# A change to a kernel

A Trainium2 kernel in Tile. Each change is traced through the code before it is run; then its result is given, and at the end why.

## The inputs

From the reference program:

~~~python
D_MODEL = 1024
BATCH = 1
SEQ = 1024
DEPTH = 2
GROUP_WIDTH = D_MODEL // 2
D_MIX = 3 * GROUP_WIDTH
BLOCK = 128
RMS_EPS = 1e-6
NEG_INF = -1e30
MLA_HEADS = 8
MLA_NOPE_DIM = 64
MLA_ROPE_DIM = 32
MLA_QK_DIM = MLA_NOPE_DIM + MLA_ROPE_DIM
MLA_V_DIM = 64
MLA_Q_LORA = 256
MLA_KV_LORA = 128
ROPE_THETA = 10000.0
CONV_DIM = GROUP_WIDTH
CONV_WIDTH = 3
SWA_HEADS = 8
SWA_KV_HEADS = 2
SWA_GROUP = SWA_HEADS // SWA_KV_HEADS
SWA_HEAD_DIM = 64
SWA_WINDOW = 128
IN_SPLITS = (
    MLA_Q_LORA, MLA_KV_LORA, MLA_ROPE_DIM, GROUP_WIDTH,
    CONV_DIM, CONV_DIM, CONV_DIM, GROUP_WIDTH,
    SWA_HEADS * SWA_HEAD_DIM, SWA_KV_HEADS * SWA_HEAD_DIM,
    SWA_KV_HEADS * SWA_HEAD_DIM, GROUP_WIDTH,
)
IN_COLS = sum(IN_SPLITS)
kernel_name = "hymba_mla_shortconv_swa_hybrid"
_drawn_inputs = setup_inputs
def setup_inputs(seed: int = 0) -> dict:
    key = jax.random.key(seed)
    ks = jax.random.split(key, 14)
    f32 = jnp.float32
    def nrm(k, shape, scale):
        return jax.random.normal(k, shape, f32) * scale
    def gain(k, n):
        return 1.0 + 0.02 * jax.random.normal(k, (DEPTH, n), f32)
    return {
        "x": jax.random.normal(ks[0], (BATCH, SEQ, D_MODEL), f32),
        "norm_g": gain(ks[1], D_MODEL),
        "w_in": nrm(ks[2], (DEPTH, D_MODEL, IN_COLS), D_MODEL ** -0.5),
        "mla_q_a_norm": gain(ks[3], MLA_Q_LORA),
        "mla_w_qb": nrm(ks[4], (DEPTH, MLA_Q_LORA, MLA_HEADS * MLA_QK_DIM), MLA_Q_LORA ** -0.5),
        "mla_kv_a_norm": gain(ks[5], MLA_KV_LORA),
        "mla_w_kvb": nrm(ks[6], (DEPTH, MLA_KV_LORA, MLA_HEADS * (MLA_NOPE_DIM + MLA_V_DIM)), MLA_KV_LORA ** -0.5),
        "mla_q_norm": gain(ks[7], MLA_QK_DIM),
        "mla_k_norm": gain(ks[8], MLA_QK_DIM),
        "conv_w": nrm(ks[9], (DEPTH, CONV_WIDTH, CONV_DIM), CONV_WIDTH ** -0.5),
        "swa_q_norm": gain(ks[10], SWA_HEAD_DIM),
        "swa_k_norm": gain(ks[11], SWA_HEAD_DIM),
        "swa_sinks": nrm(ks[12], (DEPTH, SWA_HEADS), 0.5),
        "w_out": nrm(ks[13], (DEPTH, D_MIX, D_MODEL), D_MIX ** -0.5),
    }
def setup_inputs(seed=0):
    import zlib
    import numpy as np
    out = dict(_drawn_inputs(seed))
    spreads = {}
    factors = {'norm_g': 2.693,
     'mla_q_a_norm': 8.0,
     'mla_kv_a_norm': 8.0,
     'mla_q_norm': 8.0,
     'mla_k_norm': 8.0,
     'swa_q_norm': 8.0,
     'swa_k_norm': 8.0,
     'swa_sinks': 200.0}
    for name, (base, spread) in spreads.items():
        noise = np.random.default_rng([zlib.crc32(name.encode()), seed]).standard_normal(out[name].shape)
        drawn = base * np.exp(spread * noise) if base else spread * noise
        out[name] = __import__('jax').numpy.asarray(drawn.astype(out[name].dtype))
    for name, factor in factors.items():
        out[name] = (out[name] * factor).astype(out[name].dtype)
    return out
~~~

## The kernel

This version passes the check below. Parts that the changes do not touch are left out, as marked.

~~~python
from contextlib import ExitStack, nullcontext
import numpy as np
import concourse.bass as bass
import concourse.tile as tile
from concourse import mybir
from concourse._compat import with_exitstack
from concourse.masks import make_identity
F32 = mybir.dt.float32
FR = mybir.dt.float32r
BF16 = mybir.dt.bfloat16
AF = mybir.ActivationFunctionType
ALU = mybir.AluOpType
AX = mybir.AxisListType
PSUM = bass.MemoryType.PSUM
DRAM = bass.MemoryType.DRAM
P = 128
S = 1024
D = 1024
NT = S // P
EPS = 1e-6
NEG = -1e30
QL, KL, RD = 256, 128, 32
GW = 512
H = 8
ND, VD, QK = 64, 64, 96
HALF = RD // 2
O_QL = 0
O_KL = QL
O_KR = QL + KL
O_GM = O_KR + RD
O_CH = O_GM + GW
O_CB = O_CH + GW
O_CC = O_CB + GW
O_GC = O_CC + GW
O_SQ = O_GC + GW
O_SK = O_SQ + GW
O_SV = O_SK + 128
O_GS = O_SV + 128
WMAX = 320
NG = 91
X_BEFORE, X_ALONE, X_FREE = 1, 7, 2
# ... lines 42 to 51 stand in the diff
A_QS, A_KS = [1, 2, 4, 7], [0, 1, 2, 3]
A_QQ = [6, 7, 8, 9, 12, 12, 10, 11]
A_WL0, A_WL1, A_P4 = 0, 7, 7
def f32(ap):
    return ap.bitcast(F32)
@with_exitstack
def trunk(ctx, tc, x, norm_g, w_in, w_qb, w_kvb, w_out, c_gain, c_rope, c_idb, c_ali, out):
# ... lines 59 to 61 left out
    def phase_pool(name, bufs=1):
        cm = tc.tile_pool(name=name, bufs=bufs, reuse_waits="tile")
# ... lines 64 to 66 left out
    const = ctx.enter_context(tc.tile_pool(name="const", bufs=1))
    small = ctx.enter_context(tc.tile_pool(name="small", bufs=3))
    wp = ctx.enter_context(tc.tile_pool(name="wp", bufs=8))
    big = ctx.enter_context(tc.tile_pool(name="big", bufs=8))
    dram = ctx.enter_context(tc.tile_pool(name="dram", bufs=1, space=DRAM))
    pp = {}
    def psum_plan(n_s, n_t, n_g):
        if pp:
            close(pp["cm"])
        pp["cm"] = tc.tile_pool(name=f"ps{n_s}", bufs=2, space=PSUM, reuse_waits="tile")
        pp["pool"] = pp["cm"].__enter__()
        pp["n"] = n_s, n_t, n_g
    psum_plan(1, 3, 3)
    def a16(name, dt):
        return big.tile([P, 4096], dt, name=name, tag="A16")
    def ps_s():
        return pp["pool"].tile([P, 1024], F32, name="ps_s", tag="S", bufs=pp["n"][0])
    def ps_t():
        return pp["pool"].tile([P, 512], F32, name="ps_t", tag="T", bufs=pp["n"][1])
# ... lines 86 to 93 stand in the diff
    v.memset(half, -0.5)
    gains = const.tile([P, depth, NG], F32, name="gains")
    def load_gains():
        nc.sync.dma_start(out=gains, in_=c_gain)
        v.tensor_scalar(out=sqg, in0=sqg, scalar1=0.125, scalar2=None, op0=ALU.mult)
# ... lines 99 to 103 left out
    skg = gains[:, :, 6]
    snk = gains[:, :, 7:15]
    cw = gains[:, :, 15:27].rearrange("p l (j k) -> p l j k", k=3)
    qrg = gains[:, :, 27:59].rearrange("p l (a h) -> p l a h", a=2)
    krg = gains[:, :, 59:91].rearrange("p l (a h) -> p l a h", a=2)
# ... lines 109 to 115 stand in the diff
    def w_dma(dst, src):
        last = marks.get("raw")
        with tc.issue_after(last.ins) if last else nullcontext():
            marks["raw"] = nc.sync.dma_start(out=dst, in_=src)
    def w_raw(n):
# ... lines 121 to 127 stand in the diff
        def piece(k):
            raw = w_raw(st * W)
            hi, lo = w_pair(st * W)
            off = 0
            for p in parts:
# ... lines 133 to 139 stand in the diff
                w[k + i] = hi[:, i * W:(i + 1) * W], lo[:, i * W:(i + 1) * W]
        ps_ = [lambda k=k: piece(k) for k in range(0, K, st)]
        if later is None:
            for f in ps_:
                f()
        else:
            later += ps_
        return w
    def mm3(o, pairs):
        n = len(pairs)
        for i, (lh, ll, rh, rl) in enumerate(pairs):
            pe.matmul(o, lhsT=lh, rhs=rh, start=(i == 0), stop=False)
            pe.matmul(o, lhsT=lh, rhs=rl, start=False, stop=False)
            pe.matmul(o, lhsT=ll, rhs=rh, start=False, stop=(i == n - 1))
    def rsqrt(name, ss, w, scale, eps):
        g.tensor_scalar(out=ss, in0=ss, scalar1=scale, scalar2=eps, op0=ALU.mult, op1=ALU.add)
# ... lines 156 to 158 left out
    def norm_rows(x1, gb, h):
# ... lines 160 to 162 left out
        v.scalar_tensor_tensor(out=h, in0=x1, scalar=r, in1=gb, op0=ALU.mult, op1=ALU.mult)
    def trans_rows(h, t, xT):
# ... lines 165 to 168 left out
        hf, c = t // 4, (t % 4) * P
        if hf not in xT:
            xT[hf] = tuple(a16(n, FR).rearrange("p (k q) -> p k q", k=8) for n in ("xh", "xl"))
        xh, xl = xT[hf]
        s.copy(out=xh[:, :, c:c + P], in_=tv)
        v.tensor_tensor(out=xl[:, :, c:c + P], in0=tv, in1=f32(xh[:, :, c:c + P]), op=ALU.subtract)
    xT = {}
    hx = a16("hx", F32).rearrange("p (b d) -> p b d", b=4)
    x0 = a16("x0", F32).rearrange("p (b d) -> p b d", b=4)
# ... lines 178 to 183 left out
    for hf in range(2):
# ... lines 185 to 187 left out
    def x_step(t):
        if t + 1 < NT:
            load_x0(t + 1)
        if t < NT:
            norm_rows(x0[:, t % 4], hx[:, 3], hx[:, t % 3])
        if t:
            trans_rows(hx[:, (t - 1) % 3], t - 1, xT)
    pending = [lambda t=t: x_step(t) for t in range(NT + 1)]
    for l in range(depth):
        win = w_in[l].rearrange("(k p) c -> p k c", p=P)
# ... lines 198 to 200 left out
        def xblk(t):
            (xh, xl), c = xT[t // 4], (t % 4) * P
            return [(xh[:, k, c:c + P], xl[:, k, c:c + P]) for k in range(8)]
        def group_mm(t, w, W):
            o = ps_g()[:, :W]
            mm3(o, [(a, b, *w[k]) for k, (a, b) in enumerate(xblk(t))])
            return o
        def chan_mm(w, c, hf):
            o = ps_g()
            mm3(o, [(w[k][0][:, c:c + P], w[k][1][:, c:c + P], xT[hf][0][:, k], xT[hf][1][:, k]) for k in range(8)])
            return o
        latf = a16("lat", F32)
        lat = latf[:, :NT * 384].rearrange("p (t c) -> p t c", t=NT)
        kr = latf[:, NT * 384:NT * 416].rearrange("p (t c) -> p t c", t=NT)
        sy = a16("sy", FR)
        vst = sy[:, 0:2048].rearrange("p (t a b d) -> p t a b d", t=NT, a=2, b=2)
        pts = sy[:, 2048:4096].rearrange("p (b a q) -> p b a q", b=2, a=2)
        def latent(o, n, dst):
# ... lines 219 to 221 left out
            v.tensor_scalar(out=dst, in0=o[:, :n], scalar1=r, scalar2=None, op0=ALU.mult)
        def unit_b(t, w):
            o = group_mm(t, w, 256)
            latent(o, KL, lat[:, t, QL:])
            ov = o[:, KL:256].rearrange("p (a d) -> p a d", a=2)
            s.copy(out=vst[:, t, :, 0, :], in_=ov)
            v.tensor_tensor(out=vst[:, t, :, 1, :], in0=ov, in1=f32(vst[:, t, :, 0, :]), op=ALU.subtract)
        def unit_a(t, w):
            o = group_mm(t, w, QL + RD)
            latent(o, QL, lat[:, t, :QL])
            s.copy(out=kr[:, t, :], in_=o[:, QL:])
        def load_c(kv):
            return load_w([win[:, :, O_SQ + kv * 256:O_SQ + kv * 256 + 256],
                           win[:, :, O_SK + kv * 64:O_SK + kv * 64 + 64]], 8, eng=(v, g) if kv == 1 else g)
        uc_cm = tc.tile_pool(name=f"uc{l}", bufs=2, reuse_waits="tile", side="right")
        uc = uc_cm.__enter__()
        p1_cm, p1 = phase_pool(f"p1{l}")
# ... lines 239 to 244 stand in the diff
        v.memset(f32(kst[:, :, 0:P]), 0.0)
        wq, wprob = {}, {}
        def swa_a(kv, t, w):
            o = group_mm(t, w, WMAX)
            qn = p1.tile([P, 5, 2, 64], F32, name="qn", tag="qn", bufs=2)
# ... lines 250 to 252 left out
            v.tensor_reduce(out=ss, in_=sq.rearrange("p (h d) -> p h d", h=5), axis=AX.X, op=ALU.add)
            r = rsqrt("sr", ss, 5, 1.0 / 64, EPS)
            v.tensor_tensor(
# ... lines 256 to 258 left out
                op=ALU.mult)
            wq[kv, t] = qn.rearrange("p h o d -> p (h o d)")
        def swa_b(kv, t):
            qf = wq.pop((kv, t))
# ... lines 263 to 271 left out
            v.scalar_tensor_tensor(out=kl, in0=tk[:, 0:P], scalar=skg[:, l:l + 1],
                                   in1=f32(kh), op0=ALU.mult, op1=ALU.subtract)
            s.mul(qs, tq, sqg[:, l:l + 1])
            v.scalar_tensor_tensor(out=qs[64:128], in0=tq[64:128], scalar=sqg[64:128, l:l + 1],
                                   in1=f32(qs[64:128]), op0=ALU.mult, op1=ALU.subtract)
# ... lines 277 to 282 left out
            pr = p1.tile([P, 4, 256], F32, name="pr", tag="pr", bufs=2)
            k0 = 0 if t else P
            sk4 = snk[:, l, kv * 4:kv * 4 + 4]
# ... lines 286 to 289 left out
            for h in range(4):
                so = sc[:, h * 256:(h + 1) * 256]
                v.tensor_tensor_reduce(out=so[:, k0:], in0=so[:, k0:], in1=ali[:, kv * 4 + h, k0:], scale=1.0,
                                       scalar=sk4[:, h:h + 1], op0=ALU.add, op1=ALU.max, accum_out=m[:, h:h + 1])
            v.tensor_scalar(out=nm, in0=m, scalar1=-1.0, scalar2=None, op0=ALU.mult)
            v.tensor_tensor(out=es, in0=sk4, in1=m, op=ALU.subtract)
# ... lines 296 to 298 left out
            marks["exp"] = s.activation(out=es, in_=es, func=AF.Exp)
            v.tensor_tensor(out=ls, in0=ls, in1=es, op=ALU.add)
            v.reciprocal(out=ri, in_=ls)
            for h in range(4):
                g.tensor_scalar(out=pr[:, h, k0:], in0=pr[:, h, k0:], scalar1=ri[:, h:h + 1], scalar2=1.0,
                                op0=ALU.mult, op1=ALU.mult)
            wprob[kv, t] = pr
        def swa_d(kv, t):
            pr = wprob.pop((kv, t))
            blks = (0, 1) if t else (1,)
            for blk in blks:
# ... lines 310 to 312 left out
                s.copy(out=pts[:, blk, 0], in_=tp)
                v.tensor_tensor(out=pts[:, blk, 1], in0=tp, in1=f32(pts[:, blk, 0]), op=ALU.subtract)
        def swa_e(kv, t):
            blks = (0, 1) if t else (1,)
            av = ps_g()
            for blk in blks:
                vs = vst[:, t - 1 + blk, kv].rearrange("p b d -> p (b d)")
                for a in range(2):
                    pe.matmul(av, lhsT=vs, rhs=pts[:, blk, a], start=(blk == blks[0] and a == 0),
                              stop=(blk == 1 and a == 1))
            tmp = p1.tile([P, 2, P], F32, name="otmp", tag="otmp", bufs=2)
            a4 = av.rearrange("p (k e q) -> p k e q", k=2, e=2)
            s.copy(out=tmp[0:64], in_=a4[64:128, :, 0, :])
# ... lines 326 to 361 stand in the diff
        W = {"b": load_w([win[:, :, O_KL:O_KL + KL], win[:, :, O_SV:O_SV + 128]], 8, eng=(v, g))}
        if l == 0:
            load_gains()
        W[0] = load_c(0)
# ... lines 366 to 414 stand in the diff
        if l == 0:
            for k in range(X_ALONE):
                pending.pop(0)()
                if k >= X_FREE:
                    fill(1)
        fill(nf[0])
        for i in range(len(steps) + 2):
            cur, prv, old = (steps[k] if 0 <= k < len(steps) else None for k in (i, i - 1, i - 2))
            for op in P1_ORDER:
                if op == "b" and prv:
                    swa_b(*prv)
                if op == "a" and cur:
                    swa_a(*cur, W[cur[0]])
                if op == "d" and old:
                    swa_d(*old)
                if op == "e" and old:
                    swa_e(*old)
                if op == "f":
# ... lines 433 to 462 stand in the diff
                    r = cp.tile([P, 4, P], F32, name="a12", tag="a12", bufs=1)
                else:
                    r = w_raw(512).rearrange("p (k c) -> p k c", k=4)
                c = (c1, c2)[i]
                w_dma(r, win[:, 4 * j:4 * j + 4, c:c + P])
                return r
            out = {}
            def split(n, a, e):
                h, lo = (t.rearrange("p (k c) -> p k c", k=4) for t in w_pair(512))
                s.copy(out=h, in_=a)
                e.tensor_tensor(out=lo, in0=a, in1=f32(h), op=ALU.subtract)
                out[n] = h, lo
            a11, a21, a22, a12 = raw(0, 0), raw(1, 0), raw(1, 1), raw(0, 1)
            t = cp.tile([P, 4, P], F32, name="asum", tag="asum", bufs=1)
            v.tensor_tensor(out=t, in0=a21, in1=a22, op=ALU.add)
            split(1, a11, g)
            split(5, t, g)
            v.tensor_tensor(out=a21, in0=a11, in1=a21, op=ALU.subtract)
            v.tensor_tensor(out=t, in0=t, in1=a11, op=ALU.subtract)
            split(6, t, v)
            split(7, a21, v)
            split(2, a12, g)
            v.tensor_tensor(out=t, in0=a12, in1=t, op=ALU.subtract)
# ... lines 486 to 492 stand in the diff
                (ah, al), (bh, bl) = w[n], qx[n]
                for k in range(4):
                    for i, (a, b) in enumerate(((ah, bh), (ah, bl), (al, bh))):
                        pe.matmul(o, lhsT=a[:, k], rhs=b[:, k], start=(first and k == 0 and i == 0),
                                  stop=(k == 3 and i == 2), skip_group_check=True)
            a, b, c = ps_c()
            product(a, 1, True)
            s1 = st()
            s.copy(out=s1, in_=a)
            if first:
                product(c, 5, True)
                product(a, 2, False)
# ... lines 505 to 526 stand in the diff
            s.activation(out=r, in_=o if a is None else r, func=AF.Silu)
            return r
        def group_u(j, w=None):
# ... lines 530 to 596 stand in the diff
        at_cm, at = phase_pool(f"at{l}")
        xq = {}
        def load_x(qd, hf):
            xq[qd, hf] = at.tile([P, 4, 256], F32, name="xr", tag="pt", bufs=3)
            cs = slice(qd * 256, qd * 256 + 256)
            nc.sync.dma_start(out=xq[qd, hf], in_=xin[hf * 512:hf * 512 + 512, cs].rearrange("(t p) c -> p t c", p=P))
        def unit_o(qd, t, w):
# ... lines 604 to 610 stand in the diff
                cs = slice(qd * 256, qd * 256 + 256)
                nc.sync.dma_start(out=x1p[hf * 512:hf * 512 + 512, cs].rearrange("(t p) c -> p t c", p=P), in_=xr)
        def load_o(qd):
            return load_w([wout[:, 4:12, qd * 256:qd * 256 + 256]], 8)
        wo = load_o(0)
        lhf, llf = a16("lh", FR), a16("ll", FR)
# ... lines 617 to 619 left out
        def lat_t(k, hf):
            gn = kag[:, l:l + 1] if k == 2 else qag[:, l, k:k + 1]
            tp = ps_t()
            for c in range(4):
                pe.transpose(tp[:, c * P:(c + 1) * P], lat[:, hf * 4 + c, k * P:(k + 1) * P], idn)
            dst = slice(hf * 512, hf * 512 + 512)
            s.mul(lh[:, k, dst], tp, gn)
            v.scalar_tensor_tensor(out=ll[:, k, dst], in0=tp, scalar=gn, in1=f32(lh[:, k, dst]),
                                   op0=ALU.mult, op1=ALU.subtract)
        krr = at.tile([P, NT, 2, HALF], F32, name="krr", tag="krr")
        krs = at.tile([P, NT], F32, name="krs", tag="krs")
        idb = at.tile([P, 2 * P], BF16, name="idb", tag="idb")
        nc.sync.dma_start(out=idb, in_=c_idb)
        def rope_k():
            t1 = at.tile([P, S], F32, name="rt", tag="pt", bufs=3)
            t2 = at.tile([P, S], F32, name="rab", tag="pt", bufs=3)
            cs = t1[:, 0:256].rearrange("p (t i h) -> p t i h", t=NT, i=2)
            nc.sync.dma_start(out=cs, in_=c_rope.rearrange("(t p) a h -> p t a h", p=P))
            kt = t1[:, 256:768].rearrange("p (t i a h) -> p t i a h", t=NT, i=2, a=2)
            rope_tab(kt, cs, krg, g)
            ab = t2[:, 0:512].rearrange("p (i t a h) -> p i t a h", i=2, t=NT, a=2)
            rotate(krr, kr.rearrange("p t (a h) -> p t a h", a=2), kt[:, :, 0], kt[:, :, 1], ab[:, 0], ab[:, 1])
            ksq = t2[:, 512:768].rearrange("p (t d) -> p t d", t=NT)
            s.activation(out=ksq, in_=kr, func=AF.Square)
            v.tensor_reduce(out=krs, in_=ksq, axis=AX.X, op=ALU.add)
            v.tensor_scalar(out=krs, in0=krs, scalar1=QK * EPS, scalar2=None, op0=ALU.add)
        def rope_tab(tab, cs, gain, eng):
            for i in range(2):
                for hh in range(2):
                    eng.tensor_tensor(out=tab[:, :, i, hh, :], in0=cs[:, :, i],
                                    in1=gain[:, l:l + 1, hh, :].broadcast_to([P, NT, HALF]), op=ALU.mult)
        def rotate(out4, in4, cos4, sin4, a, b, e1=g, e2=g):
            e1.tensor_tensor(out=a, in0=in4, in1=cos4, op=ALU.mult)
            e1.tensor_tensor(out=b, in0=in4, in1=sin4, op=ALU.mult)
            e2.tensor_tensor(out=out4[:, :, 0], in0=a[:, :, 0], in1=b[:, :, 1], op=ALU.subtract)
            e2.tensor_tensor(out=out4[:, :, 1], in0=a[:, :, 1], in1=b[:, :, 0], op=ALU.add)
        def at_alloc():
            A = {"pr": None}
            f = a16("qst", F32)
            A["q"] = f[:, :3072].rearrange("p (t h d) -> p t h d", t=NT, h=4)
            A["qt"] = f[:, 3072:3584].rearrange("p (t i a h) -> p t i a h", t=NT, i=2, a=2)
            A["cs"] = f[:, 3584:3840].rearrange("p (t i h) -> p t i h", t=NT, i=2)
            A["sc"] = f[:, 3968:4096].rearrange("p (s g t h) -> p s g t h", s=2, g=2, t=NT)
# ... lines 663 to 665 left out
            A["vs"] = a16("vs", FR).rearrange("p (r t h b d) -> p r t h b d", r=2, t=NT, h=2, b=2)
# ... lines 667 to 669 left out
        def split_piece(hi, lo, a, n, src, eng):
            raw = w_raw(n)
            w_dma(raw, src)
            v.tensor_copy(hi[:, a:a + n], raw)
            eng.tensor_tensor(out=lo[:, a:a + n], in0=raw, in1=f32(hi[:, a:a + n]), op=ALU.subtract)
        def load_w0():
            for a, n, src in ((0, 256, w_kvb[l][:, 0:256]), (256, 384, wq_r[:, 0, 0:384]), (640, 384, wq_r[:, 1, 0:384])):
                split_piece(*w0, a, n, src, v)
        def load_w1():
            w1 = {}
            for key, n, src in ((0, 256, w_kvb[l][:, 256:512]), (1, 512, w_kvb[l][:, 512:1024]),
                                ("q0", 384, wq_r[:, 0, 384:768]), ("q1", 384, wq_r[:, 1, 384:768])):
                w1[key] = w_pair(n)
                split_piece(*w1[key], 0, n, src, g)
            w1[1], w1[2] = [w[:, 0:256] for w in w1[1]], [w[:, 256:512] for w in w1[1]]
            return w1
        def k1(hp, j):
            if hp not in kts:
                kts[hp] = a16("kt", FR).rearrange("p (b h q) -> p b h q", b=2, h=2)
            wk = w1[hp - 1] if hp else [w[:, 0:256] for w in w0]
            o = ps_g()
            for e in range(2):
                ts = slice((2 * j + e) * P, (2 * j + e + 1) * P)
                mm3(o[:, e * 256:(e + 1) * 256], [(lh[:, 2, ts], ll[:, 2, ts], *wk)])
            o4 = o.rearrange("p (t h d) -> p t h d", t=2, h=2)
            sq = at.tile([P, 4 * QK], F32, name="asq", tag="asq", bufs=1)[:, :256].rearrange("p (t h d) -> p t h d", t=2, h=2)
            s.activation(out=sq, in_=o4[:, :, :, 0:ND], func=AF.Square)
            ss = small.tile([P, 2, 2], F32, name="ass")
            v.tensor_reduce(out=ss, in_=sq, axis=AX.X, op=ALU.add)
# ... lines 699 to 714 left out
        def k2(hp, j):
# ... lines 716 to 720 left out
            t2 = tp.rearrange("p (h q) -> p h q", h=2)
# ... lines 722 to 755 left out
        def unit_rows(hp, j, h):
            kt, prs = kts[hp], []
            if j < 2 and (j == 0 or not ctr[1] or A["pr"] is None):
                def raw():
# ... lines 760 to 770 left out
            for e in range(2):
# ... lines 772 to 777 left out
                for c0 in range(0, n, 512):
                    w = min(512, n - c0)
                    kk = slice(c0, c0 + w)
                    for ai, (a, b) in enumerate(((qh, 0), (qh, 1), (ql, 0))):
# ... lines 782 to 797 left out
                g.tensor_scalar(out=pr[:, :n], in0=pr[:, :n], scalar1=ri, scalar2=1.0, op0=ALU.mult, op1=ALU.mult)
                prs.append(pr)
                yield hp, j, h, prs
        def unit_keys(hp, j, h, prs):
            av = ps_g()[:, :256]
            for bb in range(j + 1):
                last = bb == j
                tp = ps_t()
                pt = at.tile([P, 2, 512], FR, name="pt", tag="pt", bufs=3)
                if not last:
# ... lines 808 to 817 left out
                s.copy(out=pt[:, 0, lo_c:], in_=tp[:, lo_c:])
                v.tensor_tensor(out=pt[:, 1, lo_c:], in0=tp[:, lo_c:], in1=f32(pt[:, 0, lo_c:]), op=ALU.subtract)
                for bi, (blk, q) in enumerate(order):
                    vb = A["vs"][:, hp % 2, blk, h].rearrange("p b d -> p (b d)")
                    for a in range(2):
                        q0 = P if last and q == 0 else 0
                        pe.matmul(av[:, q0:], lhsT=vb, rhs=pt[:, a, q * 256 + q0:(q + 1) * 256],
                                  start=(bb == 0 and bi == 0 and a == 0), stop=(last and bi == 1 and a == 1))
            rr, ro = slice(h * 64, h * 64 + 64), slice(64 - h * 64, 128 - h * 64)
            tmp = at.tile([P, 256], F32, name="atmp", tag="kn", bufs=4)
            s.copy(out=tmp[rr], in_=av[ro])
            v.tensor_tensor(out=tmp[rr], in0=av[rr], in1=tmp[rr], op=ALU.add)
            yv = gm[rr, hp, j * 256:(j + 1) * 256]
            g.tensor_tensor(out=yv, in0=yv, in1=tmp[rr], op=ALU.mult)
        p4 = {}
        def p4_setup():
            f = a16("p4", F32).rearrange("p (b d) -> p b d", b=4)
# ... lines 835 to 840 left out
        def p4_mm(t):
            rs = slice(t * P, (t + 1) * P)
            x1 = p4["x"][:, t % 2]
            if t + 1 < NT:
                p4_load(t + 1)
            yb = at.tile([P, 2, 4, P], FR, name="yb", tag="pt", bufs=3)
            s.copy(out=yb[:, 0], in_=gm[:, :, rs])
            v.tensor_tensor(out=yb[:, 1], in0=gm[:, :, rs], in1=f32(yb[:, 0]), op=ALU.subtract)
            for hf in range(2):
                o = ps_g()
                mm3(o, [(yb[:, 0, k], yb[:, 1, k], *wl[hf][k]) for k in range(4)])
                xs = x1[:, hf * 512:hf * 512 + 512]
                v.tensor_tensor(out=xs, in0=o, in1=xs, op=ALU.add)
            nc.sync.dma_start(out=xout[rs, :], in_=x1)
            if l < depth - 1:
                norm_rows(x1, p4["gb"], p4["h"])
# ... lines 857 to 863 stand in the diff
            start += [lambda i=i: k1(0, i), lambda i=i: q1(0, 2 * i), lambda i=i: q1(0, 2 * i + 1), lambda i=i: k2(0, i)]
        load_x(0, 0)
        w1, wlp, wl, xTn, last = None, [], [], {}, []
        p4q, p4t, n_t = [], [], [0] * 4
        k2q = []
        def p4_step():
            if p4t:
                p4_tr(p4t.pop(0))
            if p4q:
                t = p4q.pop(0)
                p4_mm(t)
                p4t.append(t)
        def lag_t():
            if last:
                j, unit = last.pop(0)
# ... lines 879 to 882 left out
        def step(unit, q=(), k=(), qq=(), first=False):
# ... lines 884 to 886 left out
            del k2q[:]
            for op in A_ORDER:
# ... lines 889 to 899 left out
                if op == "T":
# ... lines 901 to 904 left out
            last.append((u[1], u))
            k2q.extend(k)
        light = [((0, 0, 0), [(0, 1)]), ((0, 0, 1), []), ((0, 1, 0), [(0, 3)]), ((0, 1, 1), [])]
        for n in range(32):
            hf, qd, t = n // 16, n // 4 % 4, n // 16 * 4 + n % 4
            if n == O_PLAN:
                psum_plan(2, 2, 2)
# ... lines 912 to 918 left out
            if n == O_W0:
                load_w0()
            if lts and n >= O_LAT:
                lts.pop(0)()
            if n == O_GMR:
                gm = a16("gm", F32).rearrange("p (k q) -> p k q", k=4)
                nc.sync.dma_start(out=gm, in_=gm_d)
            if n == O_ALLOC:
                A = at_alloc()
            for _ in range(O_STARTS[n]):
                if start:
                    start.pop(0)()
                    if not start:
                        q2(0, 0)
            if n == 31:
                A["pr"] = a16("apr", F32).rearrange("p (b d) -> p b d", b=4)
            if O_LIGHT[n]:
                u, q = light.pop(0)
# ... lines 937 to 939 left out
        while light:
            step(*light.pop(0))
        qq = {}
        for t, m in zip((0, 1, 2, 3, 6, 7, 4, 5), A_QQ):
            qq.setdefault((m // 8, m % 8), []).append(t)
        for a in range(3):
            b = a + 1
            units = [(a + w, j, h) for w, j, h in A_UNITS]
            order = []
            for u in units:
                if u[:2] not in order:
                    order.append(u[:2])
            order = order[1:] + [(b, A_UNITS[0][1] if b < 3 else A_FINAL[0])]
            qs = {n: [o for o, m in zip(order, A_QS) if m == n] for n in range(8)}
            ks = {n: [(b, i) for i, m in enumerate(A_KS) if m == n] for n in range(8)}
# ... lines 955 to 978 left out
        xT = xTn
# ... lines 980 to 1011 left out
def kernel(**inputs):
# ... lines 1013 to 1019 left out
    for name, a in [(n, inputs[n]) for n in _INS] + consts:
        a = np.ascontiguousarray(a)
        arrays[f"in_{name}_dram"] = a
        args.append(nc.dram_tensor(f"in_{name}_dram", a.shape, _mybir.dt.from_np(a.dtype), kind="ExternalInput").ap())
    for i, (shape, dtype) in enumerate(_OUTS):
        dt = _mybir.dt.from_np(np.dtype(dtype))
        args.append(nc.dram_tensor(f"out_{i}_dram", shape, dt, kind="ExternalOutput").ap())
# ... lines 1027 to 1030 left out
~~~

## The check

Each version is built for the chip and then run in the instruction-level simulator with its race detector on. The run must end, and the outputs must be finite and agree with the reference within bounds. A version can fail by a data race, a semaphore race, a deadlock, NaN or inf, wrong values, a read of memory that it has not written, or a refusal by the build. The simulator fills memory that was never written with NaN and refuses most reads of bytes that still belong to an earlier tile. Tile gives a tile its slot at its first write; tiles of one tag take their slots in the order in which the code first writes them, while other ready work may be reordered; a deadlock over slots is found when the kernel is built.

## Change 1, to the kernel above

~~~diff
--- before.py
+++ after.py
@@ -42,10 +42,10 @@
 P1_ORDER = 'badfe'
 P1_FILL = ([0, 0, 2, 1, 0, 1, 1, 2, 1, 2, 0, 0, 2, 1, 0, 1, 0, 2, 0, 1],
            [2, 2, 2, 2, 0, 0, 2, 1, 1, 1, 1, 1, 0, 1, 1, 1, 1, 1, 1, 1])
-C1_STEP, T_STEPS = 3, (9, 14)
+C1_STEP = 3
 O_STARTS = [0, 0, 0, 0, 0, 0, 0, 0, 0, 0, 0, 0, 0, 1, 0, 0, 0, 0, 2, 0, 2, 1, 2, 1, 1, 1, 3, 2, 0, 0, 0, 0]
 O_LIGHT = [0, 0, 0, 0, 0, 0, 0, 0, 0, 0, 0, 0, 0, 0, 0, 0, 0, 0, 0, 0, 0, 0, 0, 0, 0, 0, 0, 0, 1, 1, 0, 2]
-O_PLAN, O_ALLOC, O_W0, O_LAT, O_GMR = 28, 13, 7, 6, 20
+O_PLAN, O_ALLOC, O_W0, O_LAT, O_GMR = 28, 13, 7, 9, 20
 A_ORDER = 'qk2srsT'
 A_UNITS = [[0, 3, 1], [0, 3, 0], [1, 0, 0], [0, 2, 0], [1, 0, 1], [0, 2, 1], [1, 1, 0], [1, 1, 1]]
 A_FINAL = [2, 3]
@@ -86,8 +86,7 @@
     def ps_g():
         return pp["pool"].tile([P, 512], F32, name="ps_g", tag="G", bufs=pp["n"][2])
     def ps_c():
-        t = pp["pool"].tile([P, 3 * 512], F32, name="ps_c", tag="C", bufs=2)
-        return [t[:, i * 512:i * 512 + 512] for i in range(3)]
+        return [pp["pool"].tile([P, 512], F32, name=f"ps_{c}", tag=f"C{c}", bufs=2) for c in "abc"]
     idn = const.tile([P, P], F32, name="idn")
     make_identity(nc, idn)
     half = const.tile([P, 8], F32, name="half")
@@ -109,7 +108,6 @@
     x1p = dram.tile([S, D], F32, name="x1p")
     lat_d = dram.tile([P, NT * 416], F32, name="lat_d")
     ycv_d = dram.tile([P, 4, S], F32, name="ycv_d")
-    osw_d = dram.tile([P, 4, S], F32, name="osw_d")
     gm_d = dram.tile([P, 4, S], F32, name="gm_d")
     xmid = dram.tile([S, D], F32, name="xmid")
     marks = {}
@@ -121,7 +119,7 @@
         return wp.tile([P, 2 * WMAX], F32, name="wraw", tag="raw", bufs=3)[:, :n]
     def w_pair(n):
         return [wp.tile([P, 2 * WMAX], FR, name=f"w{t}", tag=t)[:, :n] for t in ("hi", "lo")]
-    def load_w(parts, K, later=None, eng=None):
+    def load_w(parts, K, later=None, eng=None, cast=v.tensor_copy):
         W = sum(p.shape[2] for p in parts)
         st = K // 4
         w = {}
@@ -133,7 +131,7 @@
                 n = p.shape[2]
                 w_dma(raw.rearrange("p (k w) -> p k w", k=st)[:, :, off:off + n], p[:, k:k + st, :])
                 off += n
-            v.tensor_copy(hi, raw)
+            cast(out=hi, in_=raw)
             e = eng[k // st % 2] if isinstance(eng, tuple) else eng or g
             e.tensor_tensor(out=lo, in0=raw, in1=f32(hi), op=ALU.subtract)
             for i in range(st):
@@ -239,6 +237,7 @@
         ali = p1.tile([P, H, 2 * P], BF16, name="ali")
         if l:
             nc.sync.dma_start(out=ali, in_=c_ali)
+        osw = a16("osw", F32).rearrange("p (k q) -> p k q", k=4)
         sx = a16("sx", FR)
         kst = sx[:, 0:2 * 9 * P].rearrange("p (a q) -> p a q", a=2)
         qst = sx[:, 2304:2304 + 1024].rearrange("p (b q) -> p b q", b=2)
@@ -326,36 +325,27 @@
             s.copy(out=tmp[64:128], in_=a4[0:64, :, 1, :])
             for e in range(2):
                 rr = slice(e * 64, e * 64 + 64)
-                v.tensor_tensor(out=tmp[rr], in0=a4[rr, :, e, :], in1=tmp[rr], op=ALU.add)
-            nc.sync.dma_start(out=osw_d[:, 2 * kv:2 * kv + 2, t * P:(t + 1) * P], in_=tmp)
+                v.tensor_tensor(out=osw[rr, 2 * kv:2 * kv + 2, t * P:(t + 1) * P],
+                                in0=a4[rr, :, e, :], in1=tmp[rr], op=ALU.add)
         uu = {}
         def u_tile(j):
             uu[j] = uc.tile([P, S + 2], F32, name="u", tag="u", bufs=2)
             g.memset(uu[j][:, 0:2], 0.0)
-        def unit_u(j, w, c, hf):
-            o = chan_mm(w, c, hf)
-            if c == 0:
-                ch = p1.tile([P, 512], F32, name="ch", tag="gt", bufs=1)
-                s.copy(out=ch, in_=o)
-                uu[j, hf] = ch
-                return
-            if j not in uu:
-                u_tile(j)
-            v.tensor_tensor(out=uu[j][:, 2 + hf * 512:514 + hf * 512], in0=o, in1=uu.pop((j, hf)), op=ALU.mult)
-        def unit_cb(w, hf):
-            if hf == 1:
-                uu["y"] = uc.tile([P, S + 2], F32, name="u", tag="u", bufs=2)
-            yv = uu["y"][:, hf * 512:hf * 512 + 512]
-            conv(0, hf, yv)
-            v.tensor_tensor(out=yv, in0=chan_mm(w, 0, hf), in1=yv, op=ALU.mult)
+        def unit_m(w, k, hf, tmp):
+            gt = tmp()
+            s.activation(out=gt, in_=chan_mm(w, k % 2 * P, hf), func=AF.Silu)
+            nc.sync.dma_start(out=gm_d[:, k, hf * 512:hf * 512 + 512], in_=gt)
+        def unit_s(w, k, hf, tmp):
+            gt = tmp()
+            s.activation(out=gt, in_=chan_mm(w, k % 2 * P, hf), func=AF.Silu)
+            y = osw[:, k, hf * 512:hf * 512 + 512]
+            g.tensor_tensor(out=y, in0=y, in1=gt, op=ALU.mult)
         def conv(j, hf, yv):
             u = uu[j][:, hf * 512:]
             v.tensor_scalar(out=yv, in0=u[:, 0:512], scalar1=cw[:, l, j, 0:1], scalar2=None, op0=ALU.mult)
             for k in (1, 2):
                 v.scalar_tensor_tensor(out=yv, in0=u[:, k:k + 512], scalar=cw[:, l, j, k:k + 1], in1=yv,
                                        op0=ALU.mult, op1=ALU.add)
-        def win_u(j):
-            return [win[:, :, O_CH + j * P:O_CH + (j + 1) * P], win[:, :, O_CC + j * P:O_CC + (j + 1) * P]]
         if l == 0:
             for _ in range(X_BEFORE):
                 pending.pop(0)()
@@ -366,49 +356,33 @@
         if l == 0:
             nc.sync.dma_start(out=ali, in_=c_ali)
         steps = [(0, t) for t in range(NT)] + [None] + [(1, t) for t in range(NT)]
-        def fetch(key, parts):
-            W[key] = load_w(parts, 8)
+        def fetch(key, parts, **how):
+            W[key] = load_w(parts, 8, **how)
         units = [(lambda t=t: unit_b(t, W["b"])) for t in range(NT)]
         units += [(lambda t=t: unit_a(t, W["a"])) for t in range(NT)]
-        units += [(lambda j=j, c=c, hf=hf: unit_u(j, W[f"u{j}"], c, hf)) for j in range(1) for hf in range(2) for c in (0, P)]
-        units += [(lambda hf=hf: unit_cb(W["g0"], hf)) for hf in (1, 0)]
-        after = {NT - 1: ("a", [win[:, :, O_QL:O_QL + QL], win[:, :, O_KR:O_KR + RD]]), 2 * NT - 1: ("u0", win_u(0)),
-                 2 * NT + 1: ("g0", [win[:, :, O_CB:O_CB + P], win[:, :, O_GC:O_GC + P]])}
+        tmp = [lambda: p1.tile([P, 512], F32, name="gt", tag="gt", bufs=1)]
+        for f, o in ((unit_m, O_GM), (unit_s, O_GS)):
+            for jj in range(2):
+                units += [(lambda f=f, k=2 * jj + c, hf=hf: f(W["gate"], k, hf, tmp[0])) for hf in (1, 0) for c in range(2)]
+        after = {NT - 1: ("a", [win[:, :, O_QL:O_QL + QL], win[:, :, O_KR:O_KR + RD]])}
+        for n, o in enumerate((O_GM, O_GM + 256, O_GS, O_GS + 256)):
+            after[2 * NT - 1 + 4 * n] = n, [win[:, :, o:o + 256]]
         n_done = [0]
-        TT, qx = {}, {}
-        def quarter(j, n):
-            return tuple(x[:, 4 * j:4 * j + 4] for x in xT[n])
-        def t_alloc(n):
-            TT[n] = a16(f"T{n}", FR).rearrange("p (b k q) -> p b k q", b=2, k=4)
-        def t_split(k, f, h, lo):
-            s.copy(out=h[:, k], in_=f)
-            (g if k % 2 else v).tensor_tensor(out=lo[:, k], in0=f, in1=f32(h[:, k]), op=ALU.subtract)
-        def t_diff(k, tmp, a, b, e):
-            d = tmp()
-            e[0].tensor_tensor(out=d, in0=f32(a[0][:, k]), in1=f32(b[0][:, k]), op=ALU.subtract)
-            e[1].tensor_tensor(out=d, in0=d, in1=f32(a[1][:, k]), op=ALU.add)
-            e[2].tensor_tensor(out=d, in0=d, in1=f32(b[1][:, k]), op=ALU.subtract)
-            return d
-        def raw_tile():
-            return p1.tile([P, 512], F32, name="td", tag="gt", bufs=1)
-        def t_one(n, k):
-            a, b, e = {1: (quarter(0, 1), quarter(0, 0), (g, v, g)), 3: (quarter(1, 1), quarter(0, 1), (g, v, g))}[n]
-            t_split(k, t_diff(k, raw_tile, a, b, e), TT[n][:, 0], TT[n][:, 1])
-        def t_rest(k, tmp):
-            f = t_diff(k, tmp, quarter(1, 1), (TT[1][:, 0], TT[1][:, 1]), (v, g, v))
-            t_split(k, f, TT[2][:, 0], TT[2][:, 1])
-            for i in range(2):
-                (v, g)[i].tensor_tensor(out=f, in0=f32(quarter(1, 0)[i][:, k]), in1=f, op=ALU.subtract if i == 0 else ALU.add)
-            t_split(k, f, *quarter(0, 1))
         def fill(n=1):
             for _ in range(n):
                 k = n_done[0]
                 if k == len(units):
                     return
+                if k >= 2 * NT and k % 4 == 0:
+                    W["gate"] = W[k // 4 - NT // 2, "g"]
                 units[k]()
                 n_done[0] += 1
                 if k in after:
-                    fetch(*after[k])
+                    key, parts = after[k]
+                    if key == "a":
+                        fetch(key, parts)
+                    else:
+                        fetch((key, "g"), parts, **({"eng": v, "cast": s.copy} if key > 1 else {}))
                 if k == 2 * NT - 1:
                     nc.sync.dma_start(out=lat_d, in_=latf[:, :NT * 416])
         nf = P1_FILL[min(l, 1)]
@@ -433,30 +407,41 @@
                     if i == C1_STEP:
                         W[1] = load_c(1)
                     fill(nf[i + 1])
-            for n, first in ((3, T_STEPS[0]), (1, T_STEPS[1])):
-                if i == first:
-                    t_alloc(n)
-                if first <= i < first + 4:
-                    with tc.issue_after(marks["exp"].ins):
-                        t_one(n, i - first)
             if pending and i:
                 pending.pop(0)()
-        fill(len(units))
-        for hf in (1, 0):
-            gt = p1.tile([P, 512], F32, name="ch", tag="gt", bufs=1)
-            s.activation(out=gt, in_=chan_mm(W["g0"], P, hf), func=AF.Silu)
-            yv = uu["y"][:, hf * 512:hf * 512 + 512]
-            g.tensor_tensor(out=yv, in0=yv, in1=gt, op=ALU.mult)
-            nc.sync.dma_start(out=ycv_d[:, 0, hf * 512:hf * 512 + 512], in_=yv)
         close(p1_cm)
         cp_cm, cp = phase_pool(f"cp{l}")
-        psum_plan(0, 0, 0)
         def st():
             return cp.tile([P, 512], F32, name="st", tag="st", bufs=5)
-        t_alloc(2)
-        qx = {1: quarter(0, 0), 2: quarter(1, 0), 3: quarter(1, 1), 4: quarter(0, 1)}
-        for k, n in ((5, 1), (6, 2), (7, 3)):
-            qx[k] = TT[n][:, 0], TT[n][:, 1]
+        tmp[0] = st
+        tt = [a16(f"T{n}", FR).rearrange("p (b k q) -> p b k q", b=2, k=4) for n in range(3)]
+        qx = {n: tuple(x[:, 4 * j:4 * j + 4] for x in xT[hf]) for n, j, hf in ((1, 0, 0), (2, 1, 0), (3, 1, 1), (4, 0, 1))}
+        qx.update((5 + n, (t[:, 0], t[:, 1])) for n, t in enumerate(tt))
+        t2 = {}
+        def sub(o, a, b, op=ALU.subtract):
+            v.tensor_tensor(out=o, in0=a, in1=b, op=op)
+            return o
+        def whole(n, k):
+            return sub(st(), f32(qx[n][0][:, k]), f32(qx[n][1][:, k]), ALU.add)
+        def t_split(n, k, f):
+            h, lo = (x[:, k] for x in qx[n])
+            s.copy(out=h, in_=f)
+            sub(lo, f, f32(h))
+        def t_a(k):
+            a, b = whole(4, k), whole(1, k)
+            t2[k] = a, sub(b, a, b)
+            t_split(5, k, b)
+        def t_b(k):
+            if k % 2 == 0:
+                t2["u"] = uc.tile([P, S + 2], F32, name="u", tag="u", bufs=2)
+            a, b = t2[k]
+            c = whole(3, k)
+            t2[k] = sub(t2["u"][:, k % 2 * 512:k % 2 * 512 + 512], c, b)
+            t_split(6, k, t2[k])
+            t_split(7, k, sub(c, c, a))
+        def t_c(k):
+            f = whole(2, k)
+            t_split(4, k, sub(f, f, t2[k]))
         def quarters(c1, c2):
             def raw(i, j):
                 if (i, j) == (0, 1):
@@ -486,7 +471,12 @@
             split(4, a22, g)
             split(3, t, v)
             return out
-        def seven(c1, c2, c11, c21, c22, c12, w=None):
+        def in_turn(out, in0, in1, op):
+            with tc.issue_after(marks["turn"].ins) if marks.get("turn") else nullcontext():
+                r = v.tensor_tensor(out=out, in0=in0, in1=in1, op=op)
+            if "turn" in marks:
+                marks["turn"] = r
+        def seven(c1, c2, c11, c21, c22, c12, w=None, beside=()):
             first = w is not None
             w = w or quarters(c1, c2)
             def product(o, n, first):
@@ -505,22 +495,26 @@
                 c11(a)
             product(b, 6, True)
             s2 = st()
-            v.tensor_tensor(out=s2, in0=b, in1=s1, op=ALU.add)
+            in_turn(s2, b, s1, ALU.add)
             if not first:
                 product(c, 5, True)
             product(b, 7, False)
             s3 = st()
-            v.tensor_tensor(out=s3, in0=b, in1=s1, op=ALU.add)
+            in_turn(s3, b, s1, ALU.add)
+            c22(c, s3)
+            for f in beside[:1]:
+                f()
             if not first:
                 product(a, 2, False)
                 c11(a)
-            c22(c, s3)
             product(b, 4, False)
             c21(b, s1)
+            for f in beside[1:]:
+                f()
             product(c, 3, False)
             c12(c, s2)
         def plus(o, a):
-            v.tensor_tensor(out=a, in0=o, in1=a, op=ALU.add)
+            in_turn(a, o, a, ALU.add)
             return a
         def silu(o, a=None):
             r = st() if a is None else plus(o, a)
@@ -530,67 +524,67 @@
             u_tile(j)
             got = {}
             seven(O_CH + j * P, O_CC + j * P, lambda o: got.update(a=o),
-                  lambda o, a: v.tensor_tensor(out=uu[j][:, 2:514], in0=got["a"], in1=plus(o, a), op=ALU.mult),
+                  lambda o, a: in_turn(uu[j][:, 2:514], got["a"], plus(o, a), ALU.mult),
                   lambda o, a: got.update(d=plus(o, a)),
                   lambda o, a: g.tensor_tensor(out=uu[j][:, 514:1026], in0=plus(o, a), in1=got["d"], op=ALU.mult), w)
-        def group_g(j):
+        def group_g(j, beside=(), e=g):
             yv = [cp.tile([P, 512], F32, name="yv", tag="yv", bufs=3) for _ in range(2)]
+            kept.update(enumerate(yv))
             for hf in range(2):
                 conv(j, hf, yv[hf])
             def times(hf, a, e):
-                e.tensor_tensor(out=yv[hf], in0=a, in1=yv[hf], op=ALU.mult)
+                if e is v:
+                    in_turn(yv[hf], a, yv[hf], ALU.mult)
+                else:
+                    e.tensor_tensor(out=yv[hf], in0=a, in1=yv[hf], op=ALU.mult)
             def store(hf):
                 nc.sync.dma_start(out=ycv_d[:, j, hf * 512:hf * 512 + 512], in_=yv[hf])
             def last(o, a):
-                times(1, plus(o, a), g)
+                times(1, plus(o, a), e)
                 store(1)
             def c21(o, a):
-                times(0, silu(o, a), g)
+                times(0, silu(o, a), e)
                 store(0)
-            seven(O_CB + j * P, O_GC + j * P, lambda o: times(0, o, v), c21, lambda o, a: times(1, silu(o, a), g), last)
-        def group_s(jj):
-            def gate(c, hf, a):
-                y = osw[:, 2 * jj + c, hf * 512:hf * 512 + 512]
-                g.tensor_tensor(out=y, in0=y, in1=a, op=ALU.mult)
-            c = O_GS + jj * 256
-            seven(c, c + P, lambda o: gate(0, 0, silu(o)), lambda o, a: gate(1, 0, silu(o, a)),
-                  lambda o, a: gate(1, 1, silu(o, a)), lambda o, a: gate(0, 1, silu(o, a)))
-        def group_m(jj):
-            def keep(c, hf, a):
-                nc.sync.dma_start(out=gm_d[:, 2 * jj + c, hf * 512:hf * 512 + 512], in_=a)
-            c = O_GM + jj * 256
-            seven(c, c + P, lambda o: keep(0, 0, silu(o)), lambda o, a: keep(1, 0, silu(o, a)),
-                  lambda o, a: keep(1, 1, silu(o, a)), lambda o, a: keep(0, 1, silu(o, a)))
-        w = quarters(O_CH + P, O_CC + P)
-        for k in range(4):
-            t_rest(k, st)
-        osw = a16("osw", F32).rearrange("p (k q) -> p k q", k=4)
-        nc.sync.dma_start(out=osw, in_=osw_d)
-        group_u(1, w)
-        for f, j in ((group_u, 2), (group_g, 1), (group_u, 3), (group_g, 2), (group_g, 3),
-                     (group_s, 0), (group_s, 1), (group_m, 0), (group_m, 1)):
-            f(j)
-        y12 = []
-        def split_y(hf):
-            yh = a16("yh", FR).rearrange("p (k q) -> p k q", k=8)
-            yl = a16("yl", FR).rearrange("p (k q) -> p k q", k=8)
-            for k in range(8):
-                if k < 4:
-                    src = cp.tile([P, 512], F32, name="yv", tag="yv", bufs=3)
+            seven(O_CB + j * P, O_GC + j * P, lambda o: times(0, o, v), c21, lambda o, a: times(1, silu(o, a), e), last, None, beside)
+        y12, kept = {}, {}
+        def split_y(hf, ks):
+            if hf not in y12:
+                y12[hf] = [a16(n, FR).rearrange("p (k q) -> p k q", k=8) for n in ("yh", "yl")]
+            yh, yl = y12[hf]
+            for k in ks:
+                src = osw[:, k % 4, hf * 512:hf * 512 + 512] if k > 3 else kept[hf]
+                if k < 3:
+                    src = cp.tile([P, 512], F32, name="yr", tag="st", bufs=5)
                     with tc.issue_after(marks["raw"].ins):
                         nc.sync.dma_start(out=src, in_=ycv_d[:, k, hf * 512:hf * 512 + 512])
-                else:
-                    src = osw[:, k % 4, hf * 512:hf * 512 + 512]
                 s.copy(out=yh[:, k], in_=src)
-                (g if k % 4 >= 3 else v).tensor_tensor(out=yl[:, k], in0=src, in1=f32(yh[:, k]), op=ALU.subtract)
-            y12.append((yh, yl))
-        split_y(0)
+                with tc.issue_after(marks["turn"].ins):
+                    v.tensor_tensor(out=yl[:, k], in0=src, in1=f32(yh[:, k]), op=ALU.subtract)
+        for k in range(4):
+            for f in (t_a, t_b):
+                fill(1)
+                f(k)
+        while n_done[0] < len(units) - 2:
+            fill(1)
+        w = quarters(O_CH, O_CC)
+        for k in range(4):
+            if k < 2:
+                fill(1)
+            t_c(k)
+        psum_plan(0, 0, 0)
+        group_u(0, w)
+        for f, j in ((group_g, 0), (group_u, 1), (group_g, 1), (group_u, 2), (group_g, 2), (group_u, 3)):
+            f(j)
+        marks["turn"] = None
+        group_g(3, (lambda: split_y(0, range(4, 8)), lambda: split_y(0, range(4))), v)
+        split_y(1, range(4, 8))
+        split_y(1, range(4))
+        del marks["turn"]
         latf = a16("lat", F32)
         lat = latf[:, :NT * 384].rearrange("p (t c) -> p t c", t=NT)
         kr = latf[:, NT * 384:NT * 416].rearrange("p (t c) -> p t c", t=NT)
         with tc.issue_after(marks["raw"].ins):
             nc.sync.dma_start(out=latf[:, :NT * 416], in_=lat_d)
-        split_y(1)
         close(cp_cm)
         psum_plan(1, 3, 3)
         uc_cm.__exit__(None, None, None)
@@ -604,7 +598,7 @@
             o = ps_g()[:, :256]
             hf, c = t // 4, (t % 4) * P
             yh, yl = y12[hf]
-            mm3(o, [(yh[:, k, c:c + P], yl[:, k, c:c + P], *w[k]) for k in range(8)])
+            mm3(o, [(yh[:, k, c:c + P], yl[:, k, c:c + P], *w[k]) for k in (4, 5, 6, 7, 0, 1, 2, 3)])
             xr = xq[qd, hf]
             v.tensor_tensor(out=xr[:, t % 4], in0=o, in1=xr[:, t % 4], op=ALU.add)
             if t % 4 == 3:
@@ -857,7 +851,8 @@
         def p4_tr(t):
             if l < depth - 1:
                 trans_rows(p4["h"], t, xTn)
-        lts = [lambda k=k, hf=hf: lat_t(k, hf) for k, hf in ((2, 0), (2, 1), (0, 0), (1, 0), (0, 1), (1, 1))] + [rope_k]
+        lts = [lambda k=k, hf=hf: lat_t(k, hf) for k, hf in ((2, 0), (2, 1), (0, 0), (1, 0), (0, 1), (1, 1))]
+        lts.insert(2, rope_k)
         A = None
         start = []
         for i in range(4):
~~~

### Trace

1. The diff in order.
 - Constants: `T_STEPS` goes; `O_LAT` 6 → 9.
 - `ps_c`: one three-bank tile becomes tags Ca, Cb, Cc, each [P, 512], 2 bufs.
 - `osw_d` goes; `load_w` gains `cast`; `osw` becomes an A16 tile in phase 1, and `swa_e` writes it directly.
 - `unit_u`/`unit_cb` go; `unit_m`/`unit_s` come, with weights `W[(n,"g")]` and temporaries of tag gt, later st.
 - Two of the three T tiles move from phase 1 to the `cp` phase, where T2 already was (`t_a`, `t_b`, `t_c`); `psum_plan(0, 0, 0)` moves after them.
 - `in_turn`, `beside`, `c22` earlier in `seven`; `group_s`/`group_m` go; `split_y` takes k lists and reads `kept`.
 - `unit_o` k order; `rope_k` at index 2 of `lts`.

2. PSUM. `psum_plan(1, 3, 3)` is 2+3+3 = 8 banks. `psum_plan(0, 0, 0)` leaves only C tags: 3 × 2 × 2 KiB = 6 banks. Does anything use `ps_g` after the switch? The fills precede it, and the groups use only `ps_c` until `psum_plan(1, 3, 3)`. Each a, b, c now owns a whole bank, so a `start` in one clears no other's written-bits, as the Trainium skill's PSUM page limits the clearing to the bank.

3. Can `unit_s` read `osw` before `swa_e` has written it? Units: 8 b, 8 a, 8 m, 8 s; `unit_s` starts at index 24. Layer 0: X_ALONE fills at k=2..6, 5 units; `P1_FILL[0]` sums 10+7 = 17; total 22. Layer 1: 13+9 = 22. Trips run i=0..18, using nf[0]..nf[19], all 20 entries. So phase 1 stops at 22, with six m units. `swa_e(1, 7)` is at i=18, before the close. The cp loop fills 8 (22..29), the while does nothing, and `t_c` trips 0 and 1 fill 30 and 31. Every `osw` byte (kv 0 and 1, t 0..7, both halves e) is written earlier in program order, so Tile's tracking orders it.

4. Gate weights. `after[15]`, `[19]`, `[23]`, `[27]` fetch (0..3,"g"). At k=16, `k // 4 - NT // 2` is 0; at 20, 1; at 24, 2; at 28, 3. Columns `k % 2 * P` fit the 256 loaded. The keys do not collide with `W[0]`, `W[1]`. `cast=s.copy` writes FR from F32 in SBUF, the form `split` in `quarters` already has; `v` exists before `load_w`, since `v.memset(half, -0.5)` uses it.

5. A16, 8 slots of 16 KiB. Once x0 and hx are done (`x_step(8)` is popped at i=1), xh, xl of both halves, lat, sy, sx make 7; `osw` is first written at i=2: 8. How the earlier start-up fits depends on lines left out, 178-187, but nothing new is written there. In cp: lat is free after the store to `lat_d`, sy and sx after phase 1; T0..T2 take those three: 4+1+3 = 8.

6. `yh`, `yl` come in `group_g(3)` with all eight live; is a slot ever released? `beside[:1]` runs after products 5, 6, 7 are emitted, and these are the last readers of T0, T1, T2. Still to come are 2, 4, 3, which read xT only. So yh0, yl0, yh1 take the T slots; yl1 waits for an xT release, which those products bring without needing yl1. lat follows.

7. The Strassen operands. Index 5: `sub(b, a, b)` gives X4 − X1, as the old T1. Index 6: c − b = X3 − T5, as the old T2. Index 7: c − a = X3 − X4, as T3. Index 4: X2 − T6, as before. `t_c` overwrites X4, the xT[1] lower quarter, so a fill still reading xT[1] would go wrong. Units 30 and 31 have hf=0; 28 and 29 (hf=1) were emitted in the last t_a/t_b trip. The overwrite comes after every plain reader.

8. Tag st, 5 bufs: a and b held, one gt, then c: four. Tag u, 2 bufs: k=0 and k=2 take one each, halves by `k % 2 * 512`, held until `t_c`; `u_tile(0)` follows. Both sets are freed without needing a later one.

9. Tag hi/lo, 8 bufs: `quarters(O_CH, O_CC)` needs 7 pairs while gate 3 holds 4. Splits 1, 5, 6, 7 take the slots of gate 2; split 2 waits for units 30, 31, which appear later in the code. A cycle? Those units need gate 3 (already fetched), `ps_g`, a st slot and xT[0], none waiting on `quarters`. Other ready work may be reordered past a split awaiting a slot, so it drains.

10. `seven` moved: c is P5 when `c22(c, s3)` reads it; product 3 accumulates onto c afterwards, held back by the tracked read. `c11` later only needs a, and `got["a"]` is set before `c21`. In `group_u`, d is set in c22, used in c12. Operands: at most one PSUM tensor each (`got["a"]` with SBUF s1); GpSimd sees SBUF only.

11. `marks["turn"]`: set to None right before `group_g(3)`, so the first `in_turn` there uses nullcontext and sets it; by `split_y` it holds an instruction. Edges point to earlier Vector instructions only, so these edges alone form no cycle. `group_g` refers to `kept`, bound before the first call.

12. `split_y`: `kept[0]` is read in `beside[1:]`, after `c21` made its final `times(0, ...)`; `kept[1]` after `last`. yv has 3 bufs and no later allocation. For k<3, `ycv_d` rows j=0..2 were stored by groups 0..2, both halves. yr takes the two free st slots, then s1's, released by c21; s2 waits for no yr. Keys 4..7 read `osw` after the gating. `unit_o` reads all eight k.

13. `lts` now: lat_t(2,·) at n=9, 10, rope_k at 11, the rest at 12..15. The first start, k1(0,0), is at n=13 and needs `lh[:, 2]` and perhaps krs: done. q1 begins at n=18, after n=15. A16 at n=13: y's 4, lat, lh, ll, qst = 8, so `vs` may wait until lat or yh0 is freed after n=15. Those releases need lat_t, unit_o and PSUM; k1 holds one `ps_g` of three at most, the others turn over. In tag pt, rope's t1 and t2 may wait for xr to be stored, which needs no rope. That costs time only. Lines 912-918 and 663-669 are left out.

14. Weighing: the riskiest new accesses are `unit_s` on `osw`, closed by the 22-unit count, and `yh` in mid-product, closed by products 5, 6, 7 standing before `beside[:1]`. No fault followed from the printed lines; slot order around n=13 and in `quarters` is the residual risk. The forecast is a pass.

Verdict before the run: it passes the check (chance of passing: 80 in 100).

### Result

The version passed the check. It also gave the right result on a Trainium2 chip.

## Why change 1 passed

A near version read memory that it had not written, or went out of bounds:

~~~text
RuntimeError: Attempt to read data for sbuf tensor krs_4372 (id: 575) accessed memory that's potentially conflicting with
  - st_4211 (line 412, id: 547)
~~~

From that version to this one (the hunks that bear on the fault; 5 others are left out):

~~~diff
--- before.py
+++ after.py
@@ -46,5 +46,5 @@
 O_STARTS = [0, 0, 0, 0, 0, 0, 0, 0, 0, 0, 0, 0, 0, 1, 0, 0, 0, 0, 2, 0, 2, 1, 2, 1, 1, 1, 3, 2, 0, 0, 0, 0]
 O_LIGHT = [0, 0, 0, 0, 0, 0, 0, 0, 0, 0, 0, 0, 0, 0, 0, 0, 0, 0, 0, 0, 0, 0, 0, 0, 0, 0, 0, 0, 1, 1, 0, 2]
-O_PLAN, O_ALLOC, O_W0, O_LAT, O_GMR = 28, 13, 7, 12, 20
+O_PLAN, O_ALLOC, O_W0, O_LAT, O_GMR = 28, 13, 7, 9, 20
 A_ORDER = 'qk2srsT'
 A_UNITS = [[0, 3, 1], [0, 3, 0], [1, 0, 0], [0, 2, 0], [1, 0, 1], [0, 2, 1], [1, 1, 0], [1, 1, 1]]
@@ -849,5 +852,6 @@
             if l < depth - 1:
                 trans_rows(p4["h"], t, xTn)
-        lts = [lambda k=k, hf=hf: lat_t(k, hf) for k, hf in ((2, 0), (2, 1), (0, 0), (1, 0), (0, 1), (1, 1))] + [rope_k]
+        lts = [lambda k=k, hf=hf: lat_t(k, hf) for k, hf in ((2, 0), (2, 1), (0, 0), (1, 0), (0, 1), (1, 1))]
+        lts.insert(2, rope_k)
         A = None
         start = []
~~~

The easiest break was `krs`. It is a tile of pool `at`, and in the printed lines only `rope_k` writes it. The first start, `k1(0, 0)`, runs at n=13 by `O_STARTS`. Here `O_LAT` is 9 and `lts.insert(2, rope_k)` puts `rope_k` third, so it is issued at n=11. The kernel before the change had `O_LAT` 6 with `rope_k` last, at n=12, also early enough.

The near version had `O_LAT` 12 with `rope_k` last, hence n=18. Its message says a read of `krs_4372` met bytes of `st_4211`. `st` belongs to pool `cp`, closed before `at` opens; `krs` had had no write, so its bytes still counted as that old tile's. The reader is likely `k1(0, 0)`: it is the only start before n=18, though its lines on `krs` are left out.

Both edits are needed. `O_LAT` 9 with `rope_k` last gives n=15; `O_LAT` 12 with index 2 gives n=14; both follow n=13 (not run). The deciding rule comes from the stated check and the message: the simulator refuses most reads of bytes of an earlier tile before the new tile is written.

The trace in hindsight. Step 13 decided it: "lat_t(2,·) at n=9, 10, rope_k at 11", before the first start at n=13. It said "perhaps krs" because the reader's lines are left out; the near message makes that read likely.

Step 7 rightly checked operand 4 as X2 − T6.

Step 12 is false in "yr takes the two free st slots, then s1's": `c22(c, s3)` stands before `beside`, so s3's slot is released as well, ahead of s1's. The conclusion is unaffected.

The counts of 22 units, 6 banks and 8 A16 tiles recount correctly.

Steps 5, 9 and 13 leaned on left-out lines or on reordering; the pass settles those slot doubts for the build and simulator, and the chip run gave the right result.

To carry over. When a deferred unit moves within a list or its starting index changes, recompute the trip at which it is issued, and compare that with the first trip that reads each tile only it writes.
